# RWKV, convolution and memory mixer, then two scan and attention layers

A Trainium2 kernel in Tile, and a series of changes to it. Each change is traced through the code, then its result is given.

The kernel keeps the normalised activations in `hT` as pairs of float32r tiles, a high and a low part, and `mm3` forms each projection from three TensorE products accumulated in one PSUM tile. `rwkv` works through 16 units with prep, gram, chain and post stages, while `feed` traces projections from two queues at a shifted priority and spills their results to DRAM tiles in `D`. `combine` merges the RWKV, memory and convolution branches, and each of two layers then runs gated scans and differential attention before `boundary` adds the residual and, after the first layer, refills `hT`. ScalarE evaluates the functions, VectorE and GpSimd do the elementwise work, and DMAs move tiles between DRAM and SBUF. Slots are shared by tag, and dependencies tracked through tile accesses order every producer and consumer.

## The inputs

The reference program's inputs, by name, type and shape:

~~~text
x: float32 [1, 1024, 1024]
mem: float32 [1, 256, 1024]
g_norm: float32 [1, 1024]
w_in: float32 [1, 1024, 12416]
mu_shift: float32 [1, 3200]
w0: float32 [1, 1024]
w_decay_up: float32 [1, 64, 1024]
a0: float32 [1, 1024]
w_aaa_up: float32 [1, 64, 1024]
k_k: float32 [1, 1024]
k_a: float32 [1, 1024]
r_k: float32 [1, 16, 64]
gn_g: float32 [1, 1024]
gn_b: float32 [1, 1024]
w_proj_rwkv: float32 [1, 1024, 1024]
w_vres_down: float32 [0, 1024, 32]
mu_vres: float32 [0, 32]
v0: float32 [0, 1024]
w_vres_up: float32 [0, 32, 1024]
b_glu: float32 [1, 2048]
w_dw: float32 [1, 31, 1024]
b_dw: float32 [1, 1024]
ln_g: float32 [1, 1024]
ln_b: float32 [1, 1024]
w_proj_conv: float32 [1, 1024, 1024]
b_proj_conv: float32 [1, 1024]
g_mem_norm: float32 [1, 1024]
w_mem_kv: float32 [1, 1024, 2048]
w_proj_mem: float32 [1, 1024, 1024]
w_out: float32 [1, 1024, 1024]
g_final: float32 [1024]
norm_pre_2: float32 [2, 1024]
norm_post_2: float32 [2, 1024]
w_in_2: float32 [2, 1024, 4128]
w_out_2: float32 [2, 1024, 1024]
gla_wa2_fwd_2: float32 [2, 16, 128]
gla_ba_fwd_2: float32 [2, 128]
gla_wa2_bwd_2: float32 [2, 16, 128]
gla_ba_bwd_2: float32 [2, 128]
gla_norm_2: float32 [2, 64]
diff_lq1_2: float32 [2, 64]
diff_lk1_2: float32 [2, 64]
diff_lq2_2: float32 [2, 64]
diff_lk2_2: float32 [2, 64]
diff_norm_2: float32 [2, 128]
hgrn_lb_logits_2: float32 [2, 256]
hgrn_norm_2: float32 [2, 64]
~~~

## The kernel

This version passes the check below. Parts that the changes do not touch are left out, as marked.

~~~python
import math
from collections import deque
from contextlib import ExitStack
import numpy as np
import concourse.bass as bass
import concourse.tile as tile
from concourse import mybir
F32 = mybir.dt.float32
R32 = mybir.dt.float32r
BF16 = mybir.dt.bfloat16
U8 = mybir.dt.uint8
AF = mybir.ActivationFunctionType
ALU = mybir.AluOpType
AX = mybir.AxisListType
PSUM = bass.MemoryType.PSUM
DRAM = bass.MemoryType.DRAM
LATE = 400
HEADS = (slice(0, 64), slice(64, 128))
KAP = math.exp(-0.5)
_VECS = [("g_norm", 8), ("mu_shift", 25), ("w0", 8), ("a0", 8), ("k_k", 8), ("k_a", 8), ("r_k", 8),
         ("gn_g", 8), ("gn_b", 8), ("b_glu", 16), ("b_dw", 8), ("ln_g", 8), ("ln_b", 8),
         ("b_proj_conv", 8), ("g_mem_norm", 8), ("g_final", 8), ("norm_pre_2", 16), ("norm_post_2", 16)]
# ... lines 23 to 30 left out
NVEC = _o
def _consts():
    C = {}
    p = np.arange(128)
    s = p % 64
    t = np.arange(64)
    C["ident"] = np.eye(128)
    C["bones"] = (p[:, None] // 64 == p[None, :] // 64) * 1.0
    C["bctr"] = np.eye(128) - C["bones"] / 64.0
    C["ones"] = np.ones((128, 128))
    C["incl"] = (s[:, None] <= t[None, :]) * 1.0
    C["strict"] = (s[:, None] < t[None, :]) * 1.0
# ... lines 43 to 48 left out
    C["rst"] = np.tile((t != 0) * 1.0, (128, 8))
    for h in (1, 2, 4, 8, 16, 32):
        C[f"blk{h}"] = ((s[:, None] // (2 * h) == t[None, :] // (2 * h)) & (s[:, None] // h != t[None, :] // h)) * 1.0
    C["eps"] = np.tile(np.array([1e-6, 64e-5, 1e-5, 8 * math.log(2.0), 0, 0, 0, 0]), (128, 1))
    return C
_C = _consts()
_MASKS = np.ascontiguousarray(np.concatenate([_C.pop(f"blk{h}") for h in (1, 2, 4, 8, 16, 32)], axis=1).astype(np.float32))
# ... lines 56 to 59 left out
NCONST = _o
def _rope():
    d = 64
    inv = np.float32(10000.0) ** (-np.arange(0, d, 2, dtype=np.float32) / np.float32(d))
    ang = (np.arange(1024, dtype=np.float32)[None, :] * inv[:, None].astype(np.float32)).astype(np.float64)
    p = np.arange(128) % 64
    fr = p % 16 + 16 * (p // 32)
    sg = np.where(p % 32 < 16, -1.0, 1.0)
    return np.ascontiguousarray(np.stack([np.cos(ang)[fr], sg[:, None] * np.sin(ang)[fr]], 1).astype(np.float32))
def pack(inp):
    f = np.ascontiguousarray
    A = {}
    A["consts"] = f(np.concatenate([a for a in _C.values()], axis=1).astype(np.float32))
    A["xT"] = f(inp["x"][0].T.reshape(8, 128, 1024).transpose(1, 0, 2))
    A["memT"] = f(inp["mem"][0].T.reshape(8, 128, 256).transpose(1, 0, 2))
    def ctiles(w):
        n = w.shape[1] // 128
        return f(w.reshape(8, 128, n, 128).transpose(2, 1, 0, 3))
    A["w_in"] = ctiles(inp["w_in"][0])
    for n in ("w_proj_rwkv", "w_proj_conv", "w_proj_mem", "w_out", "w_mem_kv"):
        A[n] = ctiles(inp[n][0])
    A["w_up"] = f(np.concatenate([inp["w_decay_up"][0], inp["w_aaa_up"][0]], axis=0))
    cols = []
    for n, w in _VECS:
        cols.append(inp[n].reshape(w, 128).T)
    cols.append(inp["w_dw"][0].reshape(31, 8, 128).transpose(2, 1, 0).reshape(128, 248))
    gh = (np.array([0, 2, 1, 3])[:, None] * 32 + np.arange(32)[None, :]).reshape(-1)
    cols.append(inp["gla_ba_fwd_2"][:, gh].T)
    cols.append(inp["gla_ba_bwd_2"][:, gh].T)
    cols.append(np.concatenate([inp["gla_norm_2"]] * 2, axis=1).T)
    cols.append(inp["diff_norm_2"].T)
    cols.append(np.concatenate([inp["hgrn_norm_2"]] * 2, axis=1).T)
    cols.append(inp["hgrn_lb_logits_2"].reshape(4, 128).T)
    cols.append(np.concatenate([inp["diff_lq1_2"], inp["diff_lq2_2"]], axis=1).T)
    cols.append(np.concatenate([inp["diff_lk1_2"], inp["diff_lk2_2"]], axis=1).T)
    A["vecs"] = f(np.concatenate(cols, axis=1))
    w2 = inp["w_in_2"]
    rp = np.concatenate([np.arange(0, 16), np.arange(32, 48), np.arange(16, 32), np.arange(48, 64)])
    rp = (np.arange(8)[:, None] * 64 + rp[None, :]).reshape(-1)
    order = np.concatenate([gh, 128 + gh, np.arange(256, 768), 800 + rp, 1312 + rp, np.arange(1824, 4128)])
    A["w_in_2"] = f(np.stack([ctiles(w2[i][:, order]) for i in range(2)]))
    A["w_ga"] = f(w2[:, :, 768:800].reshape(2, 8, 128, 32).transpose(0, 2, 1, 3))
    A["w_out_2"] = f(np.stack([ctiles(inp["w_out_2"][i]) for i in range(2)]))
    wa = np.zeros((2, 32, 256), np.float32)
    wa[:, 0:16, 0:128] = inp["gla_wa2_fwd_2"][:, :, gh]
    wa[:, 16:32, 128:256] = inp["gla_wa2_bwd_2"][:, :, gh]
    A["w_a2"] = wa
    A["rope"] = _rope()
    A["masks"] = _MASKS
    assert A["vecs"].shape == (128, NVEC)
    return A
GQ, GK, GV, GG, DQ, DK, DV, DG, HQ, HZF, HZB, HI, HG = 0, 1, 2, 4, 6, 10, 14, 18, 22, 24, 26, 28, 30
class Kern:
    def __init__(self, tc, A, out):
        self.tc, self.nc, self.A, self.out = tc, tc.nc, A, out
        self.D = {}
    def C(self, n):
        o, w = COFF[n]
        return self.const[:, o:o + w]
    def V(self, n, j=0):
        o = VOFF[n] + j
        return self.vecs[:, o:o + 1]
    def act(self, out, in_, func=AF.Copy, **kw):
        self.nc.scalar.activation(out=out, in_=in_, func=func, **kw)
    def tt(self, out, a, b, op, eng=None):
        (eng or self.nc.vector).tensor_tensor(out=out, in0=a, in1=b, op=op)
    def mul(self, out, a, b, eng=None):
        self.tt(out, a, b, ALU.mult, eng)
    def stt(self, out, a, s, b, op0, op1):
        self.nc.vector.scalar_tensor_tensor(out=out, in0=a, scalar=s, in1=b, op0=op0, op1=op1)
    def ts(self, out, a, s1, s2, op0=ALU.mult, op1=ALU.add, eng=None):
        (eng or self.nc.vector).tensor_scalar(out=out, in0=a, scalar1=s1, scalar2=s2, op0=op0, op1=op1)
    def lo(self, out, src, hi):
        self.tt(out, src, hi.bitcast(F32), ALU.subtract)
    def wtile(self, src):
        wp, r = self.wp, []
        for k in range(0, 8, 4):
            raw = wp.tile([128, 4, 128], F32, tag="wraw", name="wraw", bufs=2)
            self.nc.sync.dma_start(out=raw, in_=src[:, k:k + 4])
            hi = wp.tile([128, 4, 128], R32, tag="whi", name="whi")
            lo = wp.tile([128, 4, 128], R32, tag="wlo", name="wlo")
            self.act(hi, raw)
            self.lo(lo, raw, hi)
            r += [(hi[:, i], lo[:, i]) for i in range(4)]
        return r
    def mm3(self, ps, w, act, sl, ks=range(8)):
        for k in ks:
            (hi, lo), (ah, al) = w[k], act[k]
            for i, (l, r) in enumerate(((hi, ah), (hi, al), (lo, ah))):
                self.nc.tensor.matmul(ps, lhsT=l, rhs=r[:, sl], start=k == 0 and i == 0, stop=k == 7 and i == 2)
    def mm(self, out, lhsT, rhs, start=True, stop=True):
        self.nc.tensor.matmul(out, lhsT=lhsT, rhs=rhs, start=start, stop=stop)
    def mm2(self, out, lhsT, rhs, start=True, stop=True):
        for h in HEADS:
            self.mm(out[h], lhsT[h], rhs[h], start, stop)
    def build(self, upto=("rwkv", "comb", "layer0", "out0", "layer1", "out1")):
        nc, tc = self.nc, self.tc
        with ExitStack() as es:
            self.cp = es.enter_context(tc.tile_pool(name="cp", bufs=1))
            self.wp = es.enter_context(tc.tile_pool(name="wp", bufs=3))
            self.dr = es.enter_context(tc.tile_pool(name="dr", bufs=1, space=DRAM))
            self.const = self.cp.tile([128, NCONST], F32, name="const")
            nc.sync.dma_start(out=self.const, in_=self.A["consts"])
            self.vecs = self.cp.tile([128, NVEC], F32, name="vecs")
            nc.sync.dma_start(out=self.vecs, in_=self.A["vecs"])
            for n in ("d_rwkv", "d_x", "d_y"):
                setattr(self, n, self.dr.tile([8, 128, 1024], F32, name=n))
            with tc.tile_pool(name="hp", bufs=1) as hp:
                self.hT = [(hp.tile([128, 1024], R32, name=f"hh{k}"), hp.tile([128, 1024], R32, name=f"hl{k}"))
                           for k in range(8)]
                self.norm_x()
                if "rwkv" in upto:
                    self.rwkv()
                if "comb" in upto:
                    self.combine()
                for l in range(2):
                    self.l = l
                    if f"layer{l}" in upto:
                        self.layer(l)
                    if f"out{l}" in upto:
                        self.layer_out(l)
    def norm_x(self):
        nc, tc = self.nc, self.tc
        with tc.tile_pool(name="nx", bufs=1) as p, tc.tile_pool(name="nxp", bufs=1, space=PSUM) as pp:
            ss = [pp.tile([128, 512], F32, name=f"ss{h}") for h in range(2)]
            xs = []
            for k in range(8):
                x = p.tile([128, 1024], F32, name=f"x{k}")
                nc.sync.dma_start(out=x, in_=self.A["xT"][:, k])
                xs.append(x)
                sq = p.tile([128, 1024], F32, tag="sq", bufs=2, name="sq")
                self.act(sq, x, AF.Square)
                for h in range(2):
                    self.mm(ss[h], self.C("ones"), sq[:, h * 512:h * 512 + 512], k == 0, k == 7)
            rs = p.tile([128, 1024], F32, name="rs")
            for h in range(2):
                sl = slice(h * 512, h * 512 + 512)
                self.act(rs[:, sl], ss[h], AF.Ln, bias=self.eps(0), scale=1.0 / 1024)
                self.act(rs[:, sl], rs[:, sl], AF.Exp, scale=-0.5)
            for k in range(8):
# ... lines 200 to 202 left out
                self.lo(self.hT[k][1], t, self.hT[k][0])
    def eps(self, i):
        o, _ = COFF["eps"]
        return self.const[:, o + i:o + i + 1]
    def spill(self, name):
        self.D[name] = self.dr.tile([128, 1024], F32, name=name)
        return self.D[name]
    def project(self, wsrc, evac, dst=None):
        w = self.wtile(wsrc)
        for h, sl in self.halves():
            ps = self.fl.tile([128, 512], F32, tag="fl", name="ps")
            self.mm3(ps, w, self.hT, sl)
            t = evac(h, sl, ps)
            if dst is not None:
                self.nc.sync.dma_start(out=dst[:, sl], in_=t)
    def staged(self):
        return self.stg.tile([128, 512], F32, tag="st", name="st")
    def p_shift(self, j, dst=None, out=None):
        mu, om = self.V("mu_shift", j), self.omu[:, j:j + 1]
        last = self.stg.tile([128, 1], F32, tag="last", name="last", bufs=2)
        def evac(h, sl, ps):
            t = self.staged() if out is None else out[:, sl]
            self.act(t, ps, scale=om)
            self.stt(t[:, 1:512], ps[:, 0:511], mu, t[:, 1:512], ALU.mult, ALU.add)
            if h == 0:
                self.act(last, ps[:, 511:512])
            else:
                self.stt(t[:, 0:1], last, mu, t[:, 0:1], ALU.mult, ALU.add)
            return t
        self.project(self.A["w_in"][j], evac, dst)
    def p_silu(self, w, dst):
        def evac(h, sl, ps):
            t = self.staged()
            self.act(t, ps, AF.Tanh, scale=0.5)
            self.stt(t, t, 1.0, ps, ALU.add, ALU.mult)
            return t
        self.project(w, evac, dst)
    def p_func(self, w, dst, func=AF.Copy, **kw):
        def evac(h, sl, ps):
            t = self.staged()
            self.act(t, ps, func, **kw)
            return t
        self.project(w, evac, dst)
    def p_glu(self, i, dst):
        ts = []
        def gate(h, sl, ps):
            t = self.staged()
            self.act(t, ps, AF.Tanh, scale=0.5, bias=self.hbg[:, i:i + 1])
            self.ts(t, t, 0.5, 0.5)
            ts.append(t)
        def evac(h, sl, ps):
            self.stt(ts[h], ps, self.V("b_glu", i), ts[h], ALU.add, ALU.mult)
            return ts[h]
        self.project(self.A["w_in"][41 + i], gate)
        self.project(self.A["w_in"][33 + i], evac, dst)
    def rwkv(self):
        nc, tc = self.nc, self.tc
        with ExitStack() as es:
            pool = lambda n, b, **kw: es.enter_context(tc.tile_pool(name=n, bufs=b, **kw))
            p1, p2, p3, p4 = self.r1, self.r2, self.r3, self.r4 = (pool("r1", 1), pool("r2", 2), pool("r3", 3),
                                                                   pool("r4", 4))
            self.stg = pool("rst", 3)
            self.fl, self.mmp, self.tp, self.gp, self.chp, self.yp = (
                pool("fl", 2, space=PSUM), pool("mmp", 1, space=PSUM), pool("tp", 2, space=PSUM),
                pool("gp", 1, space=PSUM), pool("chp", 1, space=PSUM), pool("yp", 1, space=PSUM))
            self.omu = p1.tile([128, 25], F32, name="omu")
            o = VOFF["mu_shift"]
            self.ts(self.omu, self.vecs[:, o:o + 25], -1.0, 1.0)
            self.hw0 = p1.tile([128, 16], F32, name="hw0")
            o = VOFF["w0"]
            self.ts(self.hw0, self.vecs[:, o:o + 16], 0.5, 0.0)
            self.oka = p1.tile([128, 8], F32, name="oka")
            o = VOFF["k_a"]
            self.ts(self.oka, self.vecs[:, o:o + 8], -1.0, 1.0)
            self.hbg = p1.tile([128, 8], F32, name="hbg")
            o = VOFF["b_glu"] + 8
            self.ts(self.hbg, self.vecs[:, o:o + 8], 0.5, 0.0)
            self.z16 = p1.tile([1, 128], BF16, name="z16")
            nc.vector.memset(self.z16, 0.0)
            self.L2 = [p1.tile([128, 4, 64], F32, name=f"l2{i}") for i in range(2)]
            for t in self.L2:
                nc.gpsimd.memset(t, 0.0)
            main, fill = deque(self.rwkv_stream()), deque(self.rwkv_fillers())
            def feed(q, n, late=LATE):
                with tc.high_priority(offset=-late):
                    while q and n > 0:
                        w, f = q.popleft()
                        f()
                        n -= w
            feed(main, 17, 0)
            units = [self.unit_prep(0)]
            self.unit_gram(units[0])
            units.append(self.unit_prep(1))
            for u in range(16):
                self.unit_chain(units[u], None if u % 2 == 0 else units[u - 1]["S"])
                if u < 15:
                    self.unit_gram(units[u + 1])
                if u < 14:
                    units.append(self.unit_prep(u + 2))
                self.unit_post(units[u])
                feed(main, 2)
                feed(fill, self.NF[u])
            feed(fill, 1000)
    NF = [4] * 16
# ... lines 307 to 325 left out
    def taps(self, i, h):
        nc, p1 = self.nc, self.r1
        u = p1.tile([128, 542], F32, tag="uh", name="uh")
# ... lines 329 to 335 left out
        acc = p1.tile([128, 512], F32, tag="uacc", name="uacc")
# ... lines 337 to 340 left out
    def rwkv_stream(self):
        yield 1, lambda: self.p_shift(24, self.spill("lora"))
        for pr in range(8):
            for n, j in (("k", 8), ("r", 0), ("v", 16)):
                yield 1, lambda n=n, j=j, pr=pr: self.p_shift(j + pr, self.spill(f"{n}{pr}"))
            yield 1, lambda pr=pr: self.p_silu(self.A["w_in"][25 + pr], self.spill(f"g{pr}"))
    def unit_prep(self, u):
# ... lines 348 to 351 left out
        f32 = lambda tag, pool=p1: pool.tile([128, 512], F32, tag=tag, name=tag)
        ch = lambda t: t.rearrange("p (n c) -> p n c", c=64)
        U = dict(pr=pr, sl=sl)
        def load(tag, src, pool=p2):
            t = f32(tag, pool)
            nc.sync.dma_start(out=t, in_=src[:, sl])
            return t
# ... lines 359 to 361 left out
        wup = p2.tile([128, 128], F32, tag="wup", name="wup")
        nc.sync.dma_start(out=wup, in_=self.A["w_up"][:, pr * 128:pr * 128 + 128])
        zps = mmp.tile([128, 512], F32, tag="mm", name="zps")
# ... lines 365 to 368 left out
        aps = mmp.tile([128, 512], F32, tag="mm", name="aps")
# ... lines 370 to 375 left out
        E1 = p1.tile([128, 8, 65], F32, tag="E1", name="E1")
        ecm = p2.tile([128, 8], F32, tag="ecm", name="ecm")
# ... lines 378 to 386 left out
        gN = p2.tile([128, 8], F32, tag="gN", name="gN")
# ... lines 388 to 391 left out
        nps = mmp.tile([128, 512], F32, tag="mm", name="nps")
# ... lines 393 to 400 left out
        for q in range(2):
            qs = slice(4 * q, 4 * q + 4)
            AR = p4.tile([128, 4, 128], F32, tag="AR", name="AR")
# ... lines 404 to 413 left out
        bps = mmp.tile([128, 512], F32, tag="mm", name="bps")
# ... lines 415 to 419 left out
    def unit_gram(self, U):
# ... lines 421 to 423 left out
        f32 = lambda tag, pool=p1: pool.tile([128, 512], F32, tag=tag, name=tag)
        ch = lambda t: t.rearrange("p (n c) -> p n c", c=64)
        q4 = lambda tag, pool, w=64: pool.tile([128, 4, w], F32, tag=tag, name=tag)
        ident = self.C("ident")
        NM = p1.tile([128, 8, 2, 64], F32, tag="NM", name="NM")
        mask = lambda n: self.C(n).rearrange("p (o u c) -> p o u c", o=1, u=1).to_broadcast([128, 2, 2, 64])
        YV = f32("YV", p2)
        for n in ("X", "KV", "bT", "M", "TT"):
            U[n] = []
        vps = tp.tile([128, 512], F32, tag="t", name="vps")
# ... lines 434 to 436 left out
        Vst = p1.tile([128, 8, 64], F32, tag="Vst", name="Vst")
        self.act(Vst.rearrange("p n c -> p (n c)"), vps)
        for q in range(2):
            qs = slice(4 * q, 4 * q + 4)
            AR = ARs[q]
            BK = p2.tile([128, 2, 4, 64], F32, tag="BK", name="BK")
            for x, src in enumerate((bt, kp)):
                self.mul(BK[:, x], ch(src)[:, qs], ch(ei)[:, qs])
            MM = p4.tile([128, 4, 2, 64], F32, tag="M", name="MM")
            for i in range(0, 4, 2):
                n = 4 * q + i
                g = self.gp.tile([128, 2, 4, 64], F32, tag="g", name="g")
# ... lines 449 to 453 left out
            bk = p4.tile([128, 2, 4, 64], F32, tag="bT", name="bk")
            tps = tp.tile([128, 512], F32, tag="t", name="tps")
# ... lines 456 to 461 left out
            xps = tp.tile([128, 512], F32, tag="t", name="xps")
            yvp = tp.tile([128, 512], F32, tag="t", name="yvp")
# ... lines 464 to 479 left out
        N16 = p1.tile([128, 8, 16], F32, tag="N16", name="N16")
        nc.vector.tensor_reduce(out=N16, in_=n16.rearrange("p (n b t) -> p n t b", b=4, t=16), axis=AX.X, op=ALU.add)
        T16 = p1.tile([128, 8, 16], F32, tag="T16", name="T16")
        nc.vector.tensor_copy(out=T16, in_=self.C("i16").rearrange("p (o c) -> p o c", o=1).to_broadcast([128, 8, 16]))
        for s in range(15):
            w = 15 - s
            B = p2.tile([128, 8, 16], F32, tag="B", name="B")
            nc.vector.stream_shuffle(out=B[:, :, 0:w], in_=N16[:, :, s + 1:16], mask=[s] * 16 + [16 + s] * 16)
            tm = p1.tile([128, 8, 16], F32, tag="tm", name="tm")
# ... lines 489 to 494 left out
        for q in range(2):
# ... lines 496 to 504 left out
            for lv in range(2):
                Tb = q4("Tb", p2)
                nc.vector.transpose(out=Tb, in_=T4)
                yp_ = tp.tile([128, 512], F32, tag="t", name="yps1")
# ... lines 509 to 514 left out
                TT = q4("TT", p4) if lv else T4
# ... lines 516 to 518 left out
    def unit_chain(self, U, S):
        p2, p3 = self.r2, self.r3
        gN = U["gN"]
        yps = self.yp.tile([128, 512], F32, tag="y", name="yps")
        self.mm(yps, self.z16, self.const[0:1, 0:256].bitcast(BF16), True, False)
        if S is not None:
            S1 = p3.tile([128, 64], F32, tag="S", name="S1")
            self.act(S1, S, scale=U["ecm"][:, 0:1])
            S = S1
        for n in range(8):
            q, i = divmod(n, 4)
            AR, X, gKV = U["AR"][q][:, i], U["X"][q][:, i], U["KV"][q][:, i]
            if n % 2 == 0:
                c2 = self.chp.tile([128, 2, 256], F32, tag="ch", name="ch")
            c1 = c2[:, n % 2]
            ysl = yps[:, n * 64:n * 64 + 64]
            Z = X
            if S is not None:
                self.mm2(c1[:, 0:64], AR[:, 0:64], S)
                Z = p2.tile([128, 64], F32, tag="Z", name="Z")
                self.tt(Z, c1[:, 0:64], X, ALU.add)
                gS = p2.tile([128, 64], F32, tag="gS", name="gS")
                self.stt(gS, S, gN[:, n:n + 1], gKV, ALU.mult, ALU.add)
            self.mm2(c1[:, 64:128], U["TT"][q][:, i], Z)
            SA = p2.tile([128, 64], F32, tag="SA", name="SA")
            self.act(SA, c1[:, 64:128])
            self.mm2(c1[:, 128:192], U["bT"][q][:, i], SA)
            Sn = p3.tile([128, 64], F32, tag="S", name="S")
# ... lines 547 to 550 left out
            S = Sn
        U["S"], U["y"] = S, yps
    def unit_post(self, U):
        p1, p2, pr, sl, bv = self.r1, self.r2, U["pr"], U["sl"], U["bv"]
        f32 = lambda tag, pool=p1: pool.tile([128, 512], F32, tag=tag, name=tag)
        ys = f32("ys")
        self.tt(ys, U["y"], U["YV"], ALU.add)
        cps = self.mmp.tile([128, 512], F32, tag="mm", name="cps")
# ... lines 559 to 562 left out
        vps = self.mmp.tile([128, 512], F32, tag="mm", name="vps2")
# ... lines 564 to 572 left out
        self.nc.sync.dma_start(out=self.d_rwkv[pr, :, sl], in_=bv)
    def halves(self):
        return [(h, slice(h * 512, h * 512 + 512)) for h in range(2)]
    def vhalf(self, p, name, n, width):
        t = p.tile([128, width], F32, name="h_" + n)
        o = VOFF[n]
        self.ts(t, self.vecs[:, o:o + width], 0.5, 0.0)
        return t
    def split_in(self, pool, src, o, sl, tag="raw"):
        r = pool.tile([128, 512], F32, tag=tag, name="raw")
        self.nc.sync.dma_start(out=r, in_=src[:, sl])
        self.act(o[0][:, sl], r)
        self.lo(o[1][:, sl], r, o[0][:, sl])
    def branch_tile(self, pool, b, j, O, wproj, last):
# ... lines 587 to 594 left out
        for h, sl in self.halves():
            t = pool.tile([128, 512], F32, tag="gt", name="gt")
            nc.sync.dma_start(out=t, in_=self.D[f"y{8 * b + j}"][:, sl])
            if prev:
                y = self.b4.tile([128, 512], F32, tag="yt", name="yt")
                nc.sync.dma_start(out=y, in_=ydst[:, sl])
            ps = self.fl.tile([128, 512], F32, tag="fl", name="ps")
            self.mm3(ps, w, O, sl)
            src = ps
            if last:
                src = self.b4.tile([128, 512], F32, tag="sb", name="sb")
# ... lines 606 to 614 left out
    def combine(self):
        nc, tc = self.nc, self.tc
        with ExitStack() as es:
            ob = es.enter_context(tc.tile_pool(name="ob", bufs=1))
            self.fl = es.enter_context(tc.tile_pool(name="bfl", bufs=2, space=PSUM))
            OB = [(ob.tile([128, 1024], R32, name=f"oh{j}"), ob.tile([128, 1024], R32, name=f"ol{j}")) for j in range(8)]
            with tc.tile_pool(name="b2", bufs=2) as p2:
                with ExitStack() as es2:
                    mpool = lambda n, b, **kw: es2.enter_context(tc.tile_pool(name=n, bufs=b, **kw))
                    heads = self.mem(mpool, p2, OB)
                    for j in range(8):
                        for h, sl in self.halves():
                            self.split_in(p2, self.d_rwkv[j], self.hT[j], sl)
                    for hd in range(4):
                        next(heads)
                        with tc.high_priority(offset=-LATE):
                            for j in (2 * hd, 2 * hd + 1):
                                self.branch_tile(p2, 0, j, self.hT, self.A["w_proj_rwkv"], None)
                with tc.tile_pool(name="b4", bufs=2) as b4:
                    self.b4 = b4
                    with tc.tile_pool(name="cl", bufs=1) as cl, tc.tile_pool(name="cst", bufs=2, space=PSUM) as sp:
                        with tc.high_priority(offset=-LATE):
                            for j in range(8):
                                self.branch_tile(p2, 2, j, OB, self.A["w_proj_mem"], None)
                        self.conv_ln(cl, b4, p2, sp)
                    for j in range(8):
                        self.branch_tile(p2, 1, j, self.hT, self.A["w_proj_conv"], OB)
            with (tc.tile_pool(name="bt", bufs=1) as bt, tc.tile_pool(name="b5", bufs=2) as b5,
                  tc.tile_pool(name="bst", bufs=2, space=PSUM) as sp):
                T = [bt.tile([128, 1024], F32, name=f"t{j}") for j in range(8)]
                self.boundary(b5, self.fl, sp, self.A["w_out"], OB, T, None, "fl")
    def mem(self, pool, pr, O):
# ... lines 647 to 649 left out
        mh, ml = (p1.tile([128, 8, 256], R32, name=n) for n in ("mh", "ml"))
        with self.tc.tile_pool(name="m0", bufs=1) as p0:
            xm = p0.tile([128, 8, 256], F32, name="xm")
            nc.sync.dma_start(out=xm, in_=self.A["memT"])
            ss = mmp.tile([128, 512], F32, tag="mm", name="ss")[:, 0:256]
            for k in range(8):
                sq = p0.tile([128, 256], F32, tag="P", name="sq", bufs=2)
                self.act(sq, xm[:, k], AF.Square)
                self.mm(ss, self.C("ones"), sq, k == 0, k == 7)
            rs = p0.tile([128, 256], F32, name="rs")
# ... lines 660 to 668 left out
        for hd in range(4):
            kT, vm = [], p1.tile([128, 2, 2, 256], R32, tag="vm", name="vm")
            for e in range(2):
                j = 2 * hd + e
                ps = mmp.tile([128, 512], F32, tag="mm", name="ps")[:, 0:256]
                self.mm3(ps, self.wtile(self.A["w_mem_kv"][j]), mT, slice(0, 256))
                kh, kl = (p2.tile([128, 256], R32, tag=t_, name=t_) for t_ in ("kh", "kl"))
# ... lines 676 to 678 left out
                ps = mmp.tile([128, 512], F32, tag="mm", name="ps")[:, 0:256]
                self.mm3(ps, self.wtile(self.A["w_mem_kv"][8 + j]), mT, slice(0, 256))
                vt = p1.tile([128, 256], F32, tag="vt", name="vt")
                self.act(vt, ps)
                tp = ptp.tile([128, 512], F32, tag="pt", name="tp")
# ... lines 684 to 689 left out
            for h, sl in self.halves():
                q = []
                for e in range(2):
                    qh, ql = (p1.tile([128, 512], R32, tag=f"{t_}{e}", name=t_) for t_ in ("qh", "ql"))
                    r = pr.tile([128, 512], F32, tag="raw", name="raw")
# ... lines 695 to 698 left out
                pt = [ptp.tile([128, 512], F32, tag="pt", name="pt") for _ in range(2)]
                for tt in range(4):
                    ts_ = slice(tt * 128, tt * 128 + 128)
                    sc = scp.tile([128, 256], F32, tag="sc", name="sc")
# ... lines 703 to 708 left out
                    nm = p2.tile([128, 4], F32, tag="nm", name="nm")
                    nc.vector.reduce_max(out=nm[:, 0:1], in_=sc, axis=AX.X)
                    self.ts(nm[:, 1:2], nm[:, 0:1], -1.0 / 16, 0.0)
                    P = p2.tile([128, 256], F32, tag="P", name="P")
# ... lines 713 to 717 left out
                PT = []
                for m in range(2):
                    ph, pl = (p2.tile([128, 512], R32, tag=t_, name=t_) for t_ in ("ph", "pl"))
# ... lines 721 to 723 left out
                for e in range(2):
                    t = p1.tile([128, 512], F32, tag="t", name="t")
                    nc.sync.dma_start(out=t, in_=self.D[f"mg{2 * hd + e}"][:, sl])
                    ap = mmp.tile([128, 512], F32, tag="mm", name="ap")
# ... lines 728 to 738 left out
    def conv_ln(self, cl, p2, pr, sp):
        nc = self.nc
        hg, hb = self.vhalf(cl, "g", "ln_g", 8), self.vhalf(cl, "b", "ln_b", 8)
        for h, sl in self.halves():
            U = []
            acc = cl.tile([128, 512], F32, tag="acc", name="acc")
            for j in range(8):
                r = cl.tile([128, 512], F32, tag=f"u{j}", name="r")
# ... lines 747 to 752 left out
            st = sp.tile([128, 512], F32, tag="st", name="st")
            self.mm(st, self.C("ones"), acc)
            mean = cl.tile([128, 512], F32, tag="mean", name="mean")
            self.act(mean, st, scale=1.0 / 1024)
            acc = cl.tile([128, 512], F32, tag="acc", name="acc")
            for j in range(8):
                self.tt(U[j], U[j], mean, ALU.subtract)
                sq = acc if j == 0 else p2.tile([128, 512], F32, tag="sq", name="sq")
# ... lines 761 to 763 left out
            st = sp.tile([128, 512], F32, tag="st", name="st")
# ... lines 765 to 768 left out
            for j in range(8):
                r = U[j]
                self.mul(r, r, rs)
                t = p2.tile([128, 512], F32, tag="sq", name="t")
# ... lines 773 to 775 left out
                g = pr.tile([128, 512], F32, tag="raw", name="g")
# ... lines 777 to 781 left out
    def boundary(self, p2, mmp, sp, wout, Y, T, l, tag="mm"):
# ... lines 783 to 786 left out
        W = [None] * 8
        for h, sl in self.halves():
            acc = [p2.tile([128, 512], F32, tag=f"acc{i}", name=f"acc{i}", bufs=1) for i in range(2 if l is None else 1)]
            for j in range(8):
                w = self.wtile(wout[j])
                ps = mmp.tile([128, 512], F32, tag=tag, name="ps")
                self.mm3(ps, w, Y, sl)
                t = T[j][:, sl]
                if l is None:
                    x = p2.tile([128, 512], F32, tag="raw", name="x")
# ... lines 797 to 800 left out
                for i in range(2 if l is None else 1):
                    sq = acc[i] if j == 0 else p2.tile([128, 512], F32, tag="sq", name="sq")
# ... lines 803 to 805 left out
            def rstd(a, name, scale=None):
                st = sp.tile([128, 512], F32, tag="st", name="st")
                self.mm(st, self.C("ones"), a)
                r = p2.tile([128, 512], F32, tag=name, name=name, bufs=1)
                src = st
                if scale is not None:
                    self.mul(r, st, scale)
                    self.mul(r, r, scale)
                    src = r
                self.act(r, src, AF.Ln, scale=1.0 / 1024, bias=self.eps(0))
                self.act(r, r, AF.Exp, scale=-0.5)
                return r
# ... lines 818 to 824 left out
            else:
                a = p2.tile([128, 512], F32, tag="acc1", name="a", bufs=1)
                for j in range(8):
                    t = T[j][:, sl]
                    x = p2.tile([128, 512], F32, tag="raw", name="x")
                    nc.sync.dma_start(out=x, in_=self.d_x[j, :, sl])
                    self.stt(t, t, self.V(g, g0 + j), r1, ALU.mult, ALU.mult)
                    self.tt(t, t, x, ALU.add)
                    nc.sync.dma_start(out=self.d_x[j, :, sl] if l == 0 else self.out[j, :, sl], in_=t)
                    if l == 0:
                        sq = a if j == 0 else p2.tile([128, 512], F32, tag="sq", name="sq")
                        self.act(sq, t, AF.Square)
                        if j:
                            self.tt(a, a, sq, ALU.add, eng=nc.gpsimd)
                if l == 0:
                    r2 = rstd(a, "r2")
            if nxt is not None:
                for j in range(8):
                    t = T[j][:, sl]
                    self.stt(t, t, self.V("norm_pre_2", 8 * nxt + j), r2, ALU.mult, ALU.mult)
                    self.act(self.hT[j][0][:, sl], t)
                    self.lo(self.hT[j][1][:, sl], t, self.hT[j][0][:, sl])
    def layer_out(self, l):
        nc, tc = self.nc, self.tc
        with ExitStack() as es:
            pool = lambda n, b, **kw: es.enter_context(tc.tile_pool(name=n, bufs=b, **kw))
            p1, p2, mmp, sp = pool("e1", 1), pool("e2", 2), pool("emm", 4, space=PSUM), pool("est", 2, space=PSUM)
            O = [(p1.tile([128, 1024], R32, name=f"oh{j}"), p1.tile([128, 1024], R32, name=f"ol{j}")) for j in range(8)]
            T = [p1.tile([128, 1024], F32, name=f"t{j}") for j in range(8)]
            for j in range(8):
                for h, sl in self.halves():
                    r = p2.tile([128, 512], F32, tag="raw", name="r")
                    nc.sync.dma_start(out=r, in_=self.d_y[j, :, sl])
                    self.act(O[j][0][:, sl], r)
                    self.lo(O[j][1][:, sl], r, O[j][0][:, sl])
            self.boundary(p2, mmp, sp, self.A["w_out_2"][l], O, T, l)
    def layer_stream(self, l):
        W = self.A["w_in_2"][l]
        P = lambda j, n, **kw: (1, lambda: self.p_func(W[j], self.spill(f"{n}_{l}"), **kw))
        S = lambda j, n: (1, lambda: self.p_silu(W[j], self.spill(f"{n}_{l}")))
# ... lines 865 to 881 left out
    def feed(self, q, n, late=None):
        with self.tc.high_priority(offset=-(LATE if late is None else late)):
            while q and n > 0:
                w, f = q.popleft()
                f()
                n -= w
    def load(self, pool, name, sl=slice(0, 1024), tag=None):
        t = pool.tile([128, sl.stop - sl.start], F32, tag=tag or name, name="ld")
        self.nc.sync.dma_start(out=t, in_=self.D[name][:, sl])
        return t
    def layer(self, l):
        nc, tc = self.nc, self.tc
        stream = deque(self.layer_stream(l))
        with ExitStack() as es:
            self.stg = es.enter_context(tc.tile_pool(name="lst", bufs=3))
            self.scans(l, stream)
            self.diff(l, stream)
    def finish_head(self, p, psum, tag, o, ones, inv, nw, gate, sl, dst):
        r = p.tile([128, 512], F32, tag="fr", name="fr")
        self.act(r, o, AF.Square)
        st = psum.tile([128, 512], F32, tag=tag, name="fst")
        self.mm(st, ones, r)
        self.act(r, st, AF.Ln, scale=inv, bias=self.eps(0))
        self.act(r, r, AF.Exp, scale=-0.5)
        self.stt(o, o, nw, r, ALU.mult, ALU.mult)
        g = self.load(p, gate, sl, "fg")
        self.mul(o, o, g)
        self.nc.sync.dma_start(out=dst, in_=o)
    def diff(self, l, stream):
# ... lines 911 to 913 left out
        with ExitStack() as es:
            pool = lambda n, b, **kw: es.enter_context(tc.tile_pool(name=n, bufs=b, **kw))
# ... lines 916 to 918 left out
            rope = p1.tile([128, 2, 1024], F32, name="rope")
            nc.sync.dma_start(out=rope, in_=self.A["rope"])
            lt = p1.tile([128, 8], F32, name="lt")
# ... lines 922 to 924 left out
            lps = opp.tile([128, 512], F32, tag="op", name="lps")
# ... lines 926 to 929 left out
            nw = p1.tile([128, 1], F32, name="nw")
            self.ts(nw, self.V("diff_norm", l), 0.5 * (1.0 - li), 0.0)
            def prep(hd):
                Qs = [p2.tile([128, 1024], R32, tag=f"qs{c}", name=f"qs{c}") for c in range(2)]
                Kd = [p2.tile([128, 1024], R32, tag=f"kd{c}", name=f"kd{c}") for c in range(2)]
                kl = p2.tile([128, 1024], R32, tag="kl", name="kl")
                for isk, n in ((1, "k"), (0, "q")):
                    for h, sl in self.halves():
                        x = self.load(p2, f"d{hd}{n}_{l}", sl, "rx")
                        sw = p2.tile([128, 512], F32, tag="rsw", name="rsw")
# ... lines 940 to 952 left out
                vh, vl = (p2.tile([128, 8, 128], R32, tag=t_, name=t_) for t_ in ("vh", "vl"))
                for h, sl in self.halves():
                    x = self.load(p2, f"d{hd}v_{l}", sl, "rx")
                    tp = wtp.tile([128, 512], F32, tag="wt", name="tp")
# ... lines 957 to 963 left out
            def attend(hd, ops, half):
                Qs, Kd, kl, vh, vl = ops
                sl = slice(half * 512, half * 512 + 512)
                o_ps = opp.tile([128, 512], F32, tag="op", name="o_ps")
                for pair in range(2):
                    wh, wl = (p1.tile([128, 8, 256], R32, tag=t_, name=t_) for t_ in ("wth", "wtl"))
                    for tt in range(2):
                        t0 = half * 512 + pair * 256 + tt * 128
                        P, D = [], p2.tile([128, 8], F32, tag="D", name="D")
                        for c in range(2):
                            me = HEADS[c]
                            sc = scp.tile([128, 1024], F32, tag="sc", name="sc")
# ... lines 976 to 981 left out
                            p = p3.tile([128, 1024], F32, tag="p", name="p")
# ... lines 983 to 988 left out
                        for hb in range(2):
                            wt = wtp.tile([128, 512], F32, tag="wt", name="wt")
# ... lines 991 to 1002 left out
                o = p2.tile([128, 512], F32, tag="os", name="os")
# ... lines 1004 to 1016 left out
    def p_ga(self, l):
        sp = self.s1
        wh, wl = sp.tile([128, 8, 32], R32, tag="wgah", name="wgah"), sp.tile([128, 8, 32], R32, tag="wgal", name="wgal")
# ... lines 1020 to 1023 left out
        wa2 = sp.tile([32, 256], F32, tag="wa2", name="wa2")
        self.nc.sync.dma_start(out=wa2, in_=self.A["w_a2"][l])
        dst = [self.spill(f"s0z{d}_{l}") for d in range(2)]
        for h, sl in self.halves():
            ps = self.fl.tile([128, 512], F32, tag="fl", name="ps")
# ... lines 1029 to 1031 left out
            for d in range(2):
                zp = self.fl.tile([128, 512], F32, tag="fl", name="zp")
# ... lines 1034 to 1037 left out
    def scans(self, l, stream):
        nc, tc = self.nc, self.tc
        with ExitStack() as es:
            pool = lambda n, b, **kw: es.enter_context(tc.tile_pool(name="s" + n, bufs=b, **kw))
# ... lines 1042 to 1045 left out
            self.msk = p1.tile([128, 384], U8, name="msk")
# ... lines 1047 to 1049 left out
            self.zz = p1.tile([1, 128], BF16, name="zz")
            nc.vector.memset(self.zz, 0.0)
            nw = p1.tile([128, 2], F32, name="nw")
# ... lines 1053 to 1065 left out
    NS = [(6, 4), (6, 4), (6, 4)]
    def ln1p(self, z):
        e = self.s1.tile([128, 1024], F32, tag="e", name="e")
        self.act(e, z, AF.Abs)
        self.act(e, e, AF.Exp, scale=-1.0)
        self.act(e, e, AF.Ln, bias=self.C("ones")[:, 0:1])
        return e
    def scan_prep(self, i, l, lb):
        p2 = self.s2
        G = 1 if i else 2
        dk = 64 // G
        ld = lambda n, tag: self.load(p2, f"s{i}{n}_{l}", tag=tag)
        I = dict(i=i, G=G, cells=[(slice(64 * e + g * dk, 64 * e + g * dk + dk), HEADS[e], g) for g in range(G) for e in range(2)])
        g = [ld(f"z{d}", f"g{d}") for d in range(2)]
        if i == 0:
            k = [ld("k", f"k{d}") for d in range(2)]
        else:
            k = [p2.tile([128, 1024], F32, tag=f"k{d}", name=f"k{d}") for d in range(2)]
        for d in range(2):
            z = g[d]
            e = self.ln1p(z)
            if i:
                self.stt(k[d], z, 0.0, e, ALU.max, ALU.add)
                self.act(k[d], k[d], AF.Exp, scale=-1.0)
            self.stt(z, z, 0.0, e, ALU.min, ALU.subtract)
            self.act(z, z, AF.Exp, scale=1.0 if i else 1.0 / 16)
            if i:
                if l:
                    self.ts(k[d], k[d], lb[:, 1 + i:2 + i], None, ALU.mult, ALU.bypass)
                    self.ts(z, z, lb[:, 1 + i:2 + i], lb[:, i - 1:i])
                self.ts(z, z, 1e-30, None, ALU.max, ALU.bypass)
        I.update(q=ld("q", "q"), k=k, g=g)
        return I
    def lower_bounds(self, p1):
        o = VOFF["lb"]
        l0, l1 = self.vecs[:, o:o + 2], self.vecs[:, o + 2:o + 4]
        t = p1.tile([128, 8], F32, name="lbt")
        r = p1.tile([128, 4], F32, name="lb")
# ... lines 1104 to 1116 left out
    def scan_levels(self, I):
# ... lines 1118 to 1120 left out
        T = lambda tag, pool: pool.tile([128, 1024], F32, tag=tag, name=tag)
        Vst = p1.tile([128, 2, 16, 64], F32, tag="Vst", name="Vst")
        for g in range(G):
            v = self.load(p1, f"s{I['i']}v{g}_{self.l}", tag="v")
            for hb in range(2):
                tp = self.qt.tile([128, 512], F32, tag="t", name="tp")
# ... lines 1127 to 1131 left out
        AT = p1.tile([128, 2, 1024], F32, tag="AT", name="AT")
        def pairs(KK, QQ, li):
            for g in range(G):
                for hb in range(2):
                    aps = self.qa.tile([128, 512], F32, tag="a", name="aps")
# ... lines 1137 to 1147 left out
        KK = T("kk", self.s3)
# ... lines 1149 to 1151 left out
        for li, hh in enumerate((1, 2, 4, 8, 16, 32)):
# ... lines 1153 to 1155 left out
            for d in range(2):
                t2 = tots[d].rearrange("p (b x) -> p b x", x=2)
                t = p1.tile([128, 512 if li % 2 == 0 else 256], F32, tag=f"tot{d}{li % 2}", name="tot")[:, 0:nb]
                self.mul(t, t2[:, :, 0], t2[:, :, 1])
                nt.append(t)
            KK, QQ = T("kk", self.s3), T("qq", p2)
# ... lines 1162 to 1178 left out
    def scan_out(self, I, l, nw):
# ... lines 1180 to 1185 left out
        for d in range(2):
            k = I["k"][d]
            ust = p2.tile([128, 64, 16], F32, tag="u", name="ust")
            for n0 in range(0, 16, 8):
                KT = p2.tile([128, 8, G, dk], F32, tag="KT", name="KT")
                for g in range(G):
                    tp = self.qt.tile([128, 512], F32, tag="t", name="tp")
# ... lines 1193 to 1198 left out
                up = self.qt.tile([128, 512], F32, tag="t", name="up")
# ... lines 1200 to 1204 left out
            df = p1.tile([128, 64, 16], F32, tag="e", name="df")
# ... lines 1206 to 1210 left out
            S = self.s3.tile([128, 16, 64], F32, tag="kk", name="S")
# ... lines 1212 to 1214 left out
        for g in range(G):
            for hb in range(2):
                ops = self.qo.tile([128, 512], F32, tag="o", name="ops")
# ... lines 1218 to 1230 left out
                o = p2.tile([128, 512], F32, tag="os", name="os")
# ... lines 1232 to 1235 left out
def c8(t):
    return t.rearrange("p (n c) -> p n c", c=64)
def kernel(**inputs):
# ... lines 1239 to 1243 left out
    for name, a in packed.items():
        arrays[f"in_{name}_dram"] = a
        aps[name] = nc.dram_tensor(f"in_{name}_dram", a.shape, mybir.dt.from_np(a.dtype), kind="ExternalInput").ap()
    out = nc.dram_tensor("out_0_dram", (8, 128, 1024), F32, kind="ExternalOutput").ap()
# ... lines 1248 to 1253 left out
~~~

## The check

Each version is built for the chip and then run in the instruction-level simulator with its race detector on. The run must end, and the outputs must be finite and agree with the reference within bounds. A version can fail by a data race (a PSUM bank conflict among them), a semaphore race, a deadlock, NaN or inf, wrong values, a read of memory that it has not written, or a refusal by the build. The simulator fills memory that was never written with NaN and refuses most reads of bytes that still belong to an earlier tile. Tile gives a tile its slot at its first write; tiles of one tag take their slots in the order in which the code first writes them, while other ready work may be reordered; a deadlock over slots is found when the kernel is built.

## Change 1, to the kernel above

~~~diff
--- before.py
+++ after.py
@@ -96,7 +96,7 @@
     w2 = inp["w_in_2"]
     rp = np.concatenate([np.arange(0, 16), np.arange(32, 48), np.arange(16, 32), np.arange(48, 64)])
     rp = (np.arange(8)[:, None] * 64 + rp[None, :]).reshape(-1)
-    order = np.concatenate([gh, 128 + gh, np.arange(256, 768), 800 + rp, 1312 + rp, np.arange(1824, 4128)])
+    order = np.concatenate([np.arange(0, 768), 800 + rp, 1312 + rp, np.arange(1824, 4128)])
     A["w_in_2"] = f(np.stack([ctiles(w2[i][:, order]) for i in range(2)]))
     A["w_ga"] = f(w2[:, :, 768:800].reshape(2, 8, 128, 32).transpose(0, 2, 1, 3))
     A["w_out_2"] = f(np.stack([ctiles(inp["w_out_2"][i]) for i in range(2)]))
@@ -110,8 +110,9 @@
     return A
 GQ, GK, GV, GG, DQ, DK, DV, DG, HQ, HZF, HZB, HI, HG = 0, 1, 2, 4, 6, 10, 14, 18, 22, 24, 26, 28, 30
 class Kern:
-    def __init__(self, tc, A, out):
+    def __init__(self, tc, A, out, dbg=None):
         self.tc, self.nc, self.A, self.out = tc, tc.nc, A, out
+        self.fillers = deque()
         self.D = {}
     def C(self, n):
         o, w = COFF[n]
@@ -147,6 +148,20 @@
             (hi, lo), (ah, al) = w[k], act[k]
             for i, (l, r) in enumerate(((hi, ah), (hi, al), (lo, ah))):
                 self.nc.tensor.matmul(ps, lhsT=l, rhs=r[:, sl], start=k == 0 and i == 0, stop=k == 7 and i == 2)
+    def dense(self, pool, w, act=None, tag="mm"):
+        act = act or self.hT
+        ps = [pool.tile([128, 512], F32, tag=tag, name="ps") for _ in range(2)]
+        for ks in (range(4), range(4, 8)):
+            for h, sl in self.halves():
+                self.mm3(ps[h], w, act, sl, ks)
+        return ps
+    def fill(self, n=1):
+        for _ in range(n):
+            if self.fillers:
+                self.fillers.popleft()()
+    def drain(self):
+        while self.fillers:
+            self.fill()
     def mm(self, out, lhsT, rhs, start=True, stop=True):
         self.nc.tensor.matmul(out, lhsT=lhsT, rhs=rhs, start=start, stop=stop)
     def mm2(self, out, lhsT, rhs, start=True, stop=True):
@@ -162,7 +177,7 @@
             nc.sync.dma_start(out=self.const, in_=self.A["consts"])
             self.vecs = self.cp.tile([128, NVEC], F32, name="vecs")
             nc.sync.dma_start(out=self.vecs, in_=self.A["vecs"])
-            for n in ("d_rwkv", "d_x", "d_y"):
+            for n in ("d_rwkv", "d_u", "d_am", "d_x", "d_y"):
                 setattr(self, n, self.dr.tile([8, 128, 1024], F32, name=n))
             with tc.tile_pool(name="hp", bufs=1) as hp:
                 self.hT = [(hp.tile([128, 1024], R32, name=f"hh{k}"), hp.tile([128, 1024], R32, name=f"hl{k}"))
@@ -172,6 +187,8 @@
                     self.rwkv()
                 if "comb" in upto:
                     self.combine()
+                if "l0dbg" in upto:
+                    self.dbg_h()
                 for l in range(2):
                     self.l = l
                     if f"layer{l}" in upto:
@@ -844,6 +861,28 @@
                     self.stt(t, t, self.V("norm_pre_2", 8 * nxt + j), r2, ALU.mult, ALU.mult)
                     self.act(self.hT[j][0][:, sl], t)
                     self.lo(self.hT[j][1][:, sl], t, self.hT[j][0][:, sl])
+    def dbg_h(self):
+        nc, tc = self.nc, self.tc
+        with tc.tile_pool(name="dbg", bufs=2) as p, tc.tile_pool(name="dbgp", bufs=1, space=PSUM) as pp:
+            ss = [pp.tile([128, 512], F32, name=f"ss{h}") for h in range(2)]
+            xs = []
+            for j in range(8):
+                x = p.tile([128, 1024], F32, name=f"x{j}", bufs=1)
+                nc.sync.dma_start(out=x, in_=self.A["dbgx"][j])
+                nc.sync.dma_start(out=self.d_x[j], in_=x)
+                xs.append(x)
+                sq = p.tile([128, 1024], F32, tag="sq", name="sq")
+                self.act(sq, x, AF.Square)
+                for h, sl in self.halves():
+                    self.mm(ss[h], self.C("ones"), sq[:, sl], j == 0, j == 7)
+            rs = p.tile([128, 1024], F32, name="rs", bufs=1)
+            for h, sl in self.halves():
+                self.act(rs[:, sl], ss[h], AF.Ln, bias=self.eps(0), scale=1.0 / 1024)
+            self.act(rs, rs, AF.Exp, scale=-0.5)
+            for j in range(8):
+                self.stt(xs[j], xs[j], self.V("norm_pre_2", 8 * self.dbgl + j), rs, ALU.mult, ALU.mult)
+                self.act(self.hT[j][0], xs[j])
+                self.lo(self.hT[j][1], xs[j], self.hT[j][0])
     def layer_out(self, l):
         nc, tc = self.nc, self.tc
         with ExitStack() as es:
~~~

The change packs the first 256 columns of `w_in_2` in natural order instead of through `gh`, and adds `dense`, `fill`, `drain`, `dbg_h` and the DRAM tiles `d_u` and `d_am`. Two things are to be checked: whether the q and k rows match the row order of `gla_ba`, `w_a2` and the `cells` in `scan_prep`, and whether `build` runs without needing `dbgx`, `dbgl` or the new DRAM tiles.

`gh` lists the 32-wide blocks as 0, 2, 1, 3, so `gh[32:64]` is 64 to 95 and `gh[64:96]` is 32 to 63. The diff drops it from `order` only; `cols.append(inp["gla_ba_fwd_2"][:, gh].T)` and `wa[:, 0:16, 0:128] = inp["gla_wa2_fwd_2"][:, :, gh]` keep it. Rows 32 to 63 of tiles `GQ` and `GK` now hold head 1, while those rows of the gate logits hold head 2. In `cells`, `g` 1 and `e` 0 give rows 64*0 + 1*32, again 32 to 63, paired with head 2 of the values. Rows 64 to 95 cross the other way. Only rows 0 to 31 and 96 to 127 still agree.

The default `upto` has six names and `"l0dbg"` is not one, so `dbg_h`, `dbgx` and `dbgl` stay unused. `d_u` and `d_am` are new names, which unchanged lines of a working kernel cannot need. `order` still has 768 + 512 + 512 + 2304 = 4096 columns, so nothing is refused. Heads 1 and 2 of scan 0 use each other's decays and values in both layers, and the output is wrong.

Verdict: it gives wrong values.

Result: the version gave wrong values.

~~~text
output 0 (1, 1024, 1024): relative error 5.974e-01 (under 2e-2 is asked for); farthest at (0, 807, 362): -26.827133178710938 for 14.682310104370117
~~~

## Change 2, to the kernel above

~~~diff
--- before.py
+++ after.py
@@ -14,7 +14,7 @@
 AX = mybir.AxisListType
 PSUM = bass.MemoryType.PSUM
 DRAM = bass.MemoryType.DRAM
-LATE = 400
+LATE = 100
 HEADS = (slice(0, 64), slice(64, 128))
 KAP = math.exp(-0.5)
 _VECS = [("g_norm", 8), ("mu_shift", 25), ("w0", 8), ("a0", 8), ("k_k", 8), ("k_a", 8), ("r_k", 8),
@@ -113,6 +113,8 @@
     def __init__(self, tc, A, out):
         self.tc, self.nc, self.A, self.out = tc, tc.nc, A, out
         self.D = {}
+    def tpool(self, **kw):
+        return self.tc.tile_pool(reuse_waits="tile", **kw)
     def C(self, n):
         o, w = COFF[n]
         return self.const[:, o:o + w]
@@ -147,6 +149,20 @@
             (hi, lo), (ah, al) = w[k], act[k]
             for i, (l, r) in enumerate(((hi, ah), (hi, al), (lo, ah))):
                 self.nc.tensor.matmul(ps, lhsT=l, rhs=r[:, sl], start=k == 0 and i == 0, stop=k == 7 and i == 2)
+    def dense(self, pool, w, act=None, tag="mm"):
+        act = act or self.hT
+        ps = [pool.tile([128, 512], F32, tag=tag, name="ps") for _ in range(2)]
+        for ks in (range(4), range(4, 8)):
+            for h, sl in self.halves():
+                self.mm3(ps[h], w, act, sl, ks)
+        return ps
+    def fill(self, n=1):
+        for _ in range(n):
+            if self.fillers:
+                self.fillers.popleft()()
+    def drain(self):
+        while self.fillers:
+            self.fill()
     def mm(self, out, lhsT, rhs, start=True, stop=True):
         self.nc.tensor.matmul(out, lhsT=lhsT, rhs=rhs, start=start, stop=stop)
     def mm2(self, out, lhsT, rhs, start=True, stop=True):
@@ -162,7 +178,7 @@
             nc.sync.dma_start(out=self.const, in_=self.A["consts"])
             self.vecs = self.cp.tile([128, NVEC], F32, name="vecs")
             nc.sync.dma_start(out=self.vecs, in_=self.A["vecs"])
-            for n in ("d_rwkv", "d_x", "d_y"):
+            for n in ("d_rwkv", "d_u", "d_am", "d_x", "d_y"):
                 setattr(self, n, self.dr.tile([8, 128, 1024], F32, name=n))
             with tc.tile_pool(name="hp", bufs=1) as hp:
                 self.hT = [(hp.tile([128, 1024], R32, name=f"hh{k}"), hp.tile([128, 1024], R32, name=f"hl{k}"))
@@ -172,6 +188,8 @@
                     self.rwkv()
                 if "comb" in upto:
                     self.combine()
+                if "l0dbg" in upto:
+                    self.dbg_h()
                 for l in range(2):
                     self.l = l
                     if f"layer{l}" in upto:
@@ -844,6 +862,28 @@
                     self.stt(t, t, self.V("norm_pre_2", 8 * nxt + j), r2, ALU.mult, ALU.mult)
                     self.act(self.hT[j][0][:, sl], t)
                     self.lo(self.hT[j][1][:, sl], t, self.hT[j][0][:, sl])
+    def dbg_h(self):
+        nc, tc = self.nc, self.tc
+        with tc.tile_pool(name="dbg", bufs=2) as p, tc.tile_pool(name="dbgp", bufs=1, space=PSUM) as pp:
+            ss = [pp.tile([128, 512], F32, name=f"ss{h}") for h in range(2)]
+            xs = []
+            for j in range(8):
+                x = p.tile([128, 1024], F32, name=f"x{j}", bufs=1)
+                nc.sync.dma_start(out=x, in_=self.A["dbgx"][j])
+                nc.sync.dma_start(out=self.d_x[j], in_=x)
+                xs.append(x)
+                sq = p.tile([128, 1024], F32, tag="sq", name="sq")
+                self.act(sq, x, AF.Square)
+                for h, sl in self.halves():
+                    self.mm(ss[h], self.C("ones"), sq[:, sl], j == 0, j == 7)
+            rs = p.tile([128, 1024], F32, name="rs", bufs=1)
+            for h, sl in self.halves():
+                self.act(rs[:, sl], ss[h], AF.Ln, bias=self.eps(0), scale=1.0 / 1024)
+            self.act(rs, rs, AF.Exp, scale=-0.5)
+            for j in range(8):
+                self.stt(xs[j], xs[j], self.V("norm_pre_2", 8 * self.dbgl + j), rs, ALU.mult, ALU.mult)
+                self.act(self.hT[j][0], xs[j])
+                self.lo(self.hT[j][1], xs[j], self.hT[j][0])
     def layer_out(self, l):
         nc, tc = self.nc, self.tc
         with ExitStack() as es:
~~~

The change lowers `LATE` from 400 to 100 and adds `tpool`, `dense`, `fill`, `drain`, `dbg_h` and the DRAM tiles `d_u` and `d_am`. Two things are to be checked: whether every slot wait in `stg`, `fl` and `wp` can still be met when deferred work is scheduled with the smaller offset, and whether no executed path needs `self.fillers`, `dbgx` or a `reuse_waits` argument.

`LATE` is used only as a priority offset. Which items `feed` pops depends on `n -= w`, so the traced code order is unchanged. One `project` call writes two `whi` and two `wlo` tiles in tags of three slots, two `wraw` in two, and two `fl` tiles. The `mm3` of its second half ends the weight reads, and `evac` reads each `ps` in its own half. `st` has three slots: `p_glu` holds two across its second `project`, which writes no new `st`. A `last` tile, of two slots, is read within its own `p_shift`. Each slot's old tile therefore has its last access earlier in code order than the next tile's first write. For these slots the earliest unscheduled instruction never waits on a later one, at any offset, so no circle of slots can close.

`reuse_waits` stands only inside `tpool`, and `self.fillers` only inside `fill` and `drain`. The kernel above works without those methods, so its unchanged lines call none of them. `dbg_h` is guarded by `"l0dbg"`, absent from the six names in `upto`. The two DRAM tiles are 8*128*1024*4 bytes, 4 MiB each, and supply no value to the computation.

Verdict: it passes the check.

Result: the version passed the check.

## Change 3, to the kernel above

~~~diff
--- before.py
+++ after.py
@@ -14,7 +14,7 @@
 AX = mybir.AxisListType
 PSUM = bass.MemoryType.PSUM
 DRAM = bass.MemoryType.DRAM
-LATE = 400
+LATE = 100
 HEADS = (slice(0, 64), slice(64, 128))
 KAP = math.exp(-0.5)
 _VECS = [("g_norm", 8), ("mu_shift", 25), ("w0", 8), ("a0", 8), ("k_k", 8), ("k_a", 8), ("r_k", 8),
~~~

The change lowers `LATE` from 400 to 100, so work traced under `tc.high_priority(offset=-LATE)` is deferred by a smaller offset. Two things are to be checked: whether the `feed` calls in `rwkv` and the layers still let every `stg`, `fl` and `wp` slot be released to its next tile, and whether `branch_tile` in `combine` keeps its accesses to `hT`, `OB` and `D` ordered by tracked dependencies.

Both `feed` functions pop by `n -= w` and trace `f()` at once, so `LATE` alters neither the items nor their code order. Each `project` writes two `whi` tiles over three slots; the slot that its successor's second `whi` needs was last read by the earlier `mm3`. `fl` gives each half a slot, one of two or in `diff` the only one, and `evac` reads it in that half. `st` has three slots, and `p_glu` keeps two of them only until its own stores. In code order every old tile is finished before its slot's next first write, so the earliest pending instruction can always be scheduled, with 100 as with any offset.

`branch_tile` reads `O` in `self.mm3(ps, w, O, sl)`. The calls with branch 2 read `OB`, and the later calls with branch 1 receive it as `last`; these are tracked accesses of one set of tiles, as are those of `hT`. The Trainium skill's page "DMA: Bandwidth & Descriptors" says that a DMA that reads what an earlier DMA wrote must wait on that DMA's completion semaphore. The tiles in `D` come from the pool `dr` and are tracked, so that wait is generated from the read-after-write edge, which priority does not remove. The values are unchanged.

Verdict: it passes the check.

Result: the version passed the check.
